# A change to a kernel

A Trainium2 kernel in raw Bass. Each change is traced through the code before it is run; then its result is given, and at the end why.

## The inputs

From the reference program:

~~~python
D_MODEL = 1024
BATCH = 1
SEQ = 256
DEPTH = 2
MIX_WIDTH = D_MODEL
MLA_HEADS = 8
MLA_V = (MIX_WIDTH // 2) // MLA_HEADS
MLA_NOPE = 64
MLA_ROPE = 32
MLA_Q_LORA = D_MODEL // 4
MLA_KV_LORA = D_MODEL // 8
FOX_HEADS = 8
FOX_HEAD_DIM = (MIX_WIDTH // 2) // FOX_HEADS
FOX_W = FOX_HEADS * FOX_HEAD_DIM
IN_SPLITS = (MLA_Q_LORA, MLA_KV_LORA, MLA_ROPE, FOX_W, FOX_W, FOX_W, FOX_HEADS)
IN_COLS = sum(IN_SPLITS)
Q_BLOCK = 128
ROPE_THETA = 10000.0
D_FF = D_MODEL * 7 // 2
N_EXPERTS = 8
TOP_K = 2
EPS = 1e-6
DEPTH_2 = 1
HEAD_DIM = 64
RWKV_HEADS = 8
RWKV_DIM = RWKV_HEADS * HEAD_DIM
LORA_W = 64
LORA_A = 64
LORA_G = 128
RWKV_COLS = 3 * RWKV_DIM + LORA_W + LORA_A + LORA_G
ATTN_PATTERNS = ((128, 1), (512, 4), (2048, 16))
ATTN_HEADS_PER_GROUP = 4
ATTN_HEADS = ATTN_HEADS_PER_GROUP * len(ATTN_PATTERNS)
ATTN_DIM = ATTN_HEADS * HEAD_DIM
ATTN_COLS = 3 * ATTN_DIM
ATTN_OUT_DIM = ATTN_HEADS_PER_GROUP * HEAD_DIM
ROT_DIM = HEAD_DIM // 4
ROPE_THETA_2 = 500000.0
def setup_inputs(seed=0):
    out = dict(first_inputs(seed))
    for name, value in second_inputs(seed + 1).items():
        if name != "x":
            out[name + "_2"] = value
    return out
def setup_inputs(seed=0):
    import zlib
    import numpy as np
    out = dict(_drawn_inputs(seed))
    spreads = {}
    factors = {'q_norm_g': 3.171,
     'norm1_g_2': 2.999,
     'a_gate0_2': 2.722,
     'gn_w_2': 25.458,
     'gn_b_2': 22.396,
     'q_norm_g_2': 6.99,
     'k_norm_g_2': 8.0,
     'b_merge_2': 6.474,
     'b_router_group_2': 33.715,
     'b_router_expert_2': 38.968,
     'norm2_g_2': 7.449}
    for name, (base, spread) in spreads.items():
        noise = np.random.default_rng([zlib.crc32(name.encode()), seed]).standard_normal(out[name].shape)
        drawn = base * np.exp(spread * noise) if base else spread * noise
        out[name] = jnp.asarray(drawn.astype(out[name].dtype))
    for name, factor in factors.items():
        out[name] = (out[name] * factor).astype(out[name].dtype)
    return out
~~~

## The kernel

This version passes the check below. Parts that the changes do not touch are left out, as marked.

~~~python
import itertools
from contextlib import ExitStack, nullcontext
import numpy as np
import concourse.bass as bass
from concourse import mybir
ALU = mybir.AluOpType
ACT = mybir.ActivationFunctionType
F32 = mybir.dt.float32
I32 = mybir.dt.int32
AX = mybir.AxisListType.X
P = 128
D = 1024
DT = D // P
T = 256
TT = T // P
# ... lines 16 to 22 left out
C = 64
# ... lines 24 to 31 left out
    at, out = 0, {}
# ... lines 33 to 39 left out
    at, out = 0, {}
# ... lines 41 to 61 left out
    def at(self, n):
        return self.sem, n + self.base
# ... lines 64 to 91 left out
        at = turn * self.n + (self.first + j)
# ... lines 93 to 118 left out
        at = self.starts[j % len(self.starts)]
# ... lines 120 to 140 left out
        at = (self.turned + turn) * (16 * self.per) + 16 * (j // len(self.arrived) + 1)
# ... lines 142 to 145 left out
SHARED = {"mixed_ready": "hidden_ready", "lora_done": "chain_done", "lora_out": "mid_out", "inputs_ready": "max_ready",
          "g_done": "z_done", "g_out": "z_out", "keys_ready": "kk_step", "key_squares": "state_out",
          "key_sums": "state_done", "key_roots": "inv_out", "prepared": "forget_step", "bonus_ready": "row_out",
          "bonus_sums": "mask_done", "bonus_out": "mask_out", "rot_out": "turn_out", "outer_ready": "act_step",
          "lora_arrived": "ada_arrived", "tab2_arrived": "x_arrived", "router_arrived": "ada_arrived"}
class Core:
    def __init__(self, nc, ctx, dram):
# ... lines 153 to 169 left out
        self.router = {"router1": sb("router1_w", [P, DT, 8])[:, :, :],
                       "router2": spare[:, 0:DT * 36].rearrange("p (t e) -> p t e", t=DT)}
# ... lines 172 to 274 left out
        at = 0
# ... lines 276 to 279 left out
        k, at = self.k, 0
# ... lines 281 to 333 left out
    S = k.counter
# ... lines 335 to 606 left out
def dve_angles(k, link, cos, sin, a, r, freq):
# ... lines 608 to 612 left out
    parts = (6.28125, 0.0019350051879882812, 2 * np.pi - 6.28125 - 0.0019350051879882812)
    for part in parts:
# ... lines 615 to 619 left out
def causal_attention(k, kinds, prob, pT, sums, oT):
    nc = k.nc
    S = k.counter
# ... lines 623 to 625 left out
    prob_ready, turn_done, turn_out = S("prob_ready"), S("turn_done"), S("turn_out")
# ... lines 627 to 632 left out
    with nc.Block() as block:
        @block.tensor
        def _(pe):
# ... lines 636 to 647 left out
            def turn(u):
                _, qb, _ = units[u]
                pe.wait_ge(*prob_ready.at(u + 1))
                if u >= 1:
                    pe.wait_ge(*turn_out.at(u))
# ... lines 653 to 657 left out
            def values(u):
                kind, qb, h0 = units[u]
                v = kinds[kind][2]
                pe.wait_ge(*turn_out.at(u + 1))
# ... lines 662 to 680 left out
        def _(act):
# ... lines 682 to 692 left out
            def turned_out(u):
# ... lines 694 to 700 left out
                last.then_inc(*turn_out.up())
# ... lines 702 to 744 left out
    S = k.counter
# ... lines 746 to 844 left out
def stage_route(k, m, norm_gain, shift, norm, loads=None):
    nc = k.nc
    S = k.counter
    E, W, R = m.experts, m.width, m.router_cols
# ... lines 849 to 913 left out
                link(v.tensor_reduce(col("at"), idx, AX, ALU.min))
                link(v.tensor_tensor(hot, iota[:, :, 0:n], col("at").broadcast_to([P, TT, n]), ALU.is_equal))
# ... lines 916 to 939 left out
                v.tensor_scalar(col("at"), col("m1"), 0.0, None, ALU.mult).then_inc(*S("logit_step").up())
            v.tensor_tensor(m.chosen[:, :, :], col("hot1", E), col("hot2", E), ALU.add).then_inc(*S("mask_ready").up())
            dve.wait_ge(*S("exp_done").at(1))
            link(v.tensor_scalar(col("w1"), col("w"), 1.0, None, ALU.add))
            if m.grouped:
                dve.wait_ge(*S("exp_done").at(2))
                link(v.tensor_reduce(col("gs"), col("gl"), AX, ALU.add))
                link(v.tensor_tensor(col("w1"), col("w1"), col("gs"), ALU.mult))
            link(v.reciprocal(col("w1"), col("w1")))
            link(v.tensor_tensor(col("w"), col("w"), col("w1"), ALU.mult))
            link(v.tensor_tensor(col("hot1", E), col("hot1", E), col("w1").broadcast_to([P, TT, E]), ALU.mult))
            link(v.tensor_tensor(col("hot2", E), col("hot2", E), col("w").broadcast_to([P, TT, E]), ALU.mult))
            link(v.tensor_tensor(m.gates[:, :, :], col("hot1", E), col("hot2", E), ALU.add))
            dve.wait_ge(*pe_step.at(2))
            dve.wait_ge(*S("mask_ready").at(1))
            link(v.tensor_tensor(m.place[:, :, :], k.bank[4][:, 0:2 * E].rearrange("p (t e) -> p t e", t=TT),
                                 m.chosen[:, :, :], ALU.mult))
            link(v.tensor_scalar(m.place[:, :, :], m.place[:, :, :], -1.0, None, ALU.add))
            link(v.tensor_reduce(m.fullest[:, 0:1], k.bank[4][:, 2 * E:3 * E], AX, ALU.max))
            link(v.tensor_copy(m.fullest_int[:, :], m.fullest[:, 0:1]))
    k.close()
def pick_slots(k, m, experts, link):
    W, n = m.width, experts.stop - experts.start
    for t in range(TT):
        own = m.pick[:, t, experts.start * W:experts.stop * W].rearrange("p (e w) -> p e w", e=n)
        last = k.nc.vector.tensor_tensor(own, spread(k.t("iota")[:, 0:W], n), spread_last(m.place[:, t, experts], W),
                                         ALU.is_equal)
        if t < TT - 1 or experts.start:
            link(last)
        else:
            last.then_inc(*k.counter("picks_ready").up())
def pick_rest(k, m, first, link):
    pick_slots(k, m, slice(first, m.experts), link)
    k.nc.vector.memset(m.pick[:, :, m.experts * m.width:m.experts * m.width + P], 0.0)\
        .then_inc(*k.counter("picks_ready").up())
def gate_slots(k, m, dve):
    batches = m.experts * m.width // m.block // 4
    for t in range(TT):
        if t > 0 and m.gated[t] is m.gated[0]:
            dve.wait_ge(*k.counter("turn_done").at(t * batches))
        k.nc.vector.tensor_tensor(m.gated[t].rearrange("p (e w) -> p e w", e=m.experts),
                                  m.pick[:, t, 0:m.experts * m.width].rearrange("p (e w) -> p e w", e=m.experts),
                                  spread_last(m.gates[:, t, :], m.width), ALU.mult)\
            .then_inc(*k.counter("mask_ready").up())
def gate_turns(k, m, pe, t, banks):
    B, batches = m.block, m.experts * m.width // m.block // 4
    pe.wait_ge(*k.counter("mask_ready").at(t + 1))
    for b in range(batches):
        n = t * batches + b
        if n >= len(banks):
            pe.wait_ge(*k.counter("turn_out").at(n - len(banks) + 1))
        for i in range(4):
            mm = k.nc.tensor.transpose(banks[n % len(banks)][0:B, i * P:(i + 1) * P],
                                       m.gated[t][:, (4 * b + i) * B:(4 * b + i + 1) * B], k.t("ident"))
        mm.then_inc(*k.counter("turn_done").up())
def gate_out(k, m, act, t, banks):
    B, batches = m.block, m.experts * m.width // m.block // 4
    for b in range(batches):
        n = t * batches + b
        act.wait_ge(*k.counter("turn_done").at(n + 1))
        k.nc.scalar.activation(m.gate_t[0:B, 4 * b:4 * b + 4, t * P:(t + 1) * P],
                               banks[n % len(banks)][0:B, :].rearrange("p (g n) -> p g n", g=4), ACT.Copy)\
            .then_inc(*k.counter("turn_out").up())
def next_round(k, m, link):
    for t in range(TT):
# ... lines 1005 to 1010 stand in the diff
def stage_blocks(k, m, loads, head, later=False, when=None):
    nc = k.nc
    S = k.counter
    W, G = m.width, m.experts
    R = W // TILE
    xg, silu, hidden, turned, y = m.xg, m.silu, m.hidden, m.turned, m.y
    picked, xg_ready = S("picked"), S("xg_ready")
    silu_done, hidden_ready = S("silu_done"), S("hidden_ready")
    flip_done, flip_out = S("flip_done"), S("flip_out")
    y_ready, spread_done, acc_done = S("y_ready"), S("spread_done"), S("acc_done")
    gate_bank, up_bank = k.bank[0:3], k.bank[3:6]
    flip_bank = (k.bank[6], k.bank[7], k.bank[6], k.bank[0], k.bank[1], k.bank[2])
    sum_bank = (k.bank[6][:, 0:T], k.bank[6][:, T:2 * T], k.bank[7][:, 0:T])
    gather_bank, spread_bank = (k.bank[3], k.bank[4]), (k.bank[5], k.bank[4])
    gate_banks = k.bank[6:8]
    looped = when is not None
    span = (WIDE, NARROW)
    parts = (WIDE // P, NARROW // P)
    primed = [hidden_ready, flip_done, acc_done]
    for c in primed:
        c.prime()
    def opened(eng):
        return when(eng) if looped else nullcontext()
    with nc.Block() as block:
        @block.sync
        def _(sp):
            with opened(sp):
                if looped:
                    for j in range(loads.n):
                        loads.load(sp, j)
                    with sp.Fori(1, G) as g:
                        for j in range(loads.n):
                            loads.load(sp, j, g)
                else:
                    for g in range(G):
                        for j in range(RING if g == 0 else 0, loads.n):
                            loads.load(sp, j, g)
                    head(sp)
        @block.tensor
        def _(pe):
            def gather(g, half):
                if not looped and g == 1:
                    pe.wait_ge(*S("picks_ready").at(2))
                for i in range(4):
                    for t in range(TT):
                        mm = nc.tensor.matmul(gather_bank[half][:, i * W:(i + 1) * W],
                                              m.h_tok[:, t, (4 * half + i) * P:(4 * half + i + 1) * P],
                                              m.pick[:, t, bass.ds(g * W, W)] if looped else
                                              m.pick[:, t, g * W:(g + 1) * W],
                                              start=(t == 0), stop=(t == TT - 1))
                mm.then_inc(*picked.up())
            def spread_out(g):
                pe.wait_ge(*y_ready.at(g * 2 + 2))
                for q in range(4):
                    pe.wait_ge(*acc_done.at(g * 4 + max(q - 1, 0)))
                    for i in range(2):
                        mm = nc.tensor.matmul(spread_bank[q % 2][:, i * T:(i + 1) * T],
                                              y[:, (2 * q + i) * P:(2 * q + i + 1) * P],
                                              m.gate_t[0:W, bass.ds(g, 1), :] if looped else
                                              m.gate_t[0:W, g, :], start=True, stop=True)
                    mm.then_inc(*spread_done.up())
            def project(g, first, banks, width, depth=range(DT)):
                for t in depth:
                    w = loads.ready(pe, first + t, g).rearrange("p (i n) -> p i n", i=QUADS)
# ... lines 1075 to 1080 left out
            def flips(g, c):
                for r in range(R):
# ... lines 1083 to 1085 left out
                    for f in range(parts[c]):
# ... lines 1087 to 1089 left out
            def down(g, j):
                c, j0 = (0, 32) if j < 40 else (1, 40)
                w = loads.ready(pe, j, g).rearrange("p (f n) -> p f n", f=2)
                for f2 in range(2):
                    i, f = divmod(2 * (j - j0) + f2, parts[c])
# ... lines 1095 to 1102 left out
            def expert(g):
# ... lines 1104 to 1108 left out
                if not looped and g == 0:
# ... lines 1110 to 1113 left out
                    pe.wait_ge(*S("turn_out").at(4))
# ... lines 1115 to 1132 left out
            with opened(pe):
                if looped:
                    for t in range(TT):
                        gate_turns(k, m, pe, t, gate_banks)
                    pe.wait_ge(*S("turn_out").at(4))
# ... lines 1138 to 1140 left out
                for half in range(2):
                    if looped:
                        for i in range(4):
                            for t in range(TT):
                                mm = nc.tensor.matmul(gather_bank[half][:, i * W:(i + 1) * W],
                                                      m.h_tok[:, t, (4 * half + i) * P:(4 * half + i + 1) * P],
                                                      m.pick[:, t, 0:W], start=(t == 0), stop=(t == TT - 1))
# ... lines 1148 to 1189 left out
        def _(dve):
            v = nc.vector
            def take(g, half):
                dve.wait_ge(*picked.at(g * 2 + (half + 1)))
                v.tensor_copy(xg[:, 4 * half:4 * half + 4, :], gather_bank[half][:, 0:4 * W].rearrange(
# ... lines 1195 to 1201 left out
            def expert(g):
                if not looped and g > 0:
                    collect(g - 1)
                for c in range(2):
# ... lines 1206 to 1211 left out
                    for r in range(R):
                        dve.wait_ge(*flip_done.at(g * 6 + (3 * c + r + 1)))
                        n = parts[c]
# ... lines 1215 to 1259 left out
def stage_lanes(k, m, loads, nxt, later=False, when=lambda eng: nullcontext()):
    nc = k.nc
    S = k.counter
    W = m.width
    lanes, depth, per_proj, per_half = lane_plan(W)
    G = m.experts // lanes
    up_end = 2 * per_proj
    xg, silu, hidden, turned, y = m.xg, m.silu, m.hidden, m.turned, m.y
    picked, xg_ready = S("picked"), S("xg_ready")
    silu_done, hidden_ready = S("silu_done"), S("hidden_ready")
    flip_done, flip_out = S("flip_done"), S("flip_out")
    y_ready, spread_done, acc_done = S("y_ready"), S("spread_done"), S("acc_done")
    gate_bank, up_bank, flip_bank = k.bank[2], k.bank[3], k.bank[2]
    gather_bank, spread_bank = (k.bank[5], k.bank[6]), (k.bank[4], k.bank[7])
    gate_banks = [k.bank[i] for i in (0, 1, 4, 7)]
    first = 0 if later else 1
    turns = G - first
    primed = [hidden_ready, acc_done]
    for c in primed:
        c.prime()
    with nc.Block() as block:
        @block.sync
        def _(sp):
            with when(sp):
                if loads.eager:
                    loads.head(sp)
                loads.rest(sp)
                with sp.Fori(1, G) as g:
                    for j in range(loads.n):
                        loads.load(sp, j, g)
                if nxt is not None:
                    nxt.head(sp)
        @block.tensor
        def _(pe):
            with when(pe):
                def gather(g, half):
                    for i in range(4):
                        for t in range(TT):
                            mm = nc.tensor.matmul(gather_bank[half][:, i * P:(i + 1) * P],
                                                  m.h_tok[:, t, (4 * half + i) * P:(4 * half + i + 1) * P],
                                                  m.pick[:, t, bass.ds(g * P, P)] if not isinstance(g, int) else
                                                  m.pick[:, t, g * P:(g + 1) * P],
                                                  start=(t == 0), stop=(t == TT - 1))
                    mm.then_inc(*picked.up())
                def group(g, gates=False):
                    pe.wait_ge(*xg_ready.at(g * 2 + 2))
                    for j in range(up_end):
                        if gates and j == per_proj:
                            gate_turns(k, m, pe, 0, gate_banks)
                        w = loads.ready(pe, j, g).rearrange("p (t e f) -> p t e f", t=depth, e=lanes)
                        for i in range(depth):
                            t = depth * (j % per_proj) + i
                            for e in range(lanes):
                                own = slice(e * W, (e + 1) * W)
                                mm = nc.tensor.matmul((gate_bank if j < per_proj else up_bank)[own, :], xg[:, t, own],
                                                      w[:, i, e, :], start=(t == 0), stop=(t == DT - 1))
                        mm.then_inc(loads.ring.used, 1)
                    if gates:
                        gate_turns(k, m, pe, 1, gate_banks)
                        pe.wait_ge(*S("picks_ready").at(2))
                    gather(g + 1, 0)
                    pe.wait_ge(*hidden_ready.at(g + 1))
                    for f in range(4):
                        mm = nc.tensor.transpose(flip_bank[:, f * P:(f + 1) * P], hidden[:, f * P:(f + 1) * P],
                                                 k.t("ident"))
                    mm.then_inc(*flip_done.up())
# ... lines 1326 to 1332 stand in the diff
                        for i in range(depth):
                            f = depth * (j % per_half) + i
                            for e in range(lanes):
                                own = slice(e * W, (e + 1) * W)
                                mm = nc.tensor.matmul(k.bank[half][own, :], turned[:, f, own], w[:, i, e, :],
                                                      start=(f == 0), stop=(f == 3))
                        mm.then_inc(loads.ring.used, 1)
                    for q in range(4):
                        if q % 2 == 0:
                            pe.wait_ge(*y_ready.at(g * 2 + (q // 2 + 1)))
                        pe.wait_ge(*acc_done.at(g * 4 + max(q - 1, 0)))
                        for i in range(2):
                            mm = nc.tensor.matmul(spread_bank[q % 2][:, i * T:(i + 1) * T],
                                                  y[:, (2 * q + i) * P:(2 * q + i + 1) * P],
                                                  m.gate_t[:, g if isinstance(g, int) else bass.ds(g, 1), :],
                                              start=True, stop=True)
                        mm.then_inc(*spread_done.up())
# ... lines 1350 to 1356 stand in the diff
                gather(0, 0)
                gather(0, 1)
                if not later:
                    group(0, True)
                with pe.Fori(first, G) as g:
                    group(g)
                picked.count += 2 * (turns - 1)
                spread_done.count += 4 * (turns - 1)
                flip_done.repeat(1, turns)
        @block.scalar
        def _(act):
            with when(act):
                def group(g):
                    act.wait_ge(*loads.done(per_proj - 1, g))
                    act.wait_ge(*hidden_ready.at(g))
                    nc.scalar.activation(silu[:, :], gate_bank[:, :], ACT.Silu).then_inc(*silu_done.up())
                if later:
                    for t in range(TT):
                        gate_out(k, m, act, t, gate_banks)
                else:
                    group(0)
                    for t in range(TT):
                        gate_out(k, m, act, t, gate_banks)
                with act.Fori(first, G) as g:
                    group(g)
                silu_done.repeat(1, turns)
        @block.vector
        def _(dve):
            with when(dve):
                v = nc.vector
                def take(g, half):
                    dve.wait_ge(*picked.at(g * 2 + (half + 1)))
                    v.tensor_copy(xg[:, 4 * half:4 * half + 4, :],
                                  gather_bank[half][:, :].rearrange("p (t n) -> p t n", t=4)).then_inc(*xg_ready.up())
                for i, c in enumerate(primed):
                    nc.vector.memset(m.mark[:, i:i + 1], 0.0).then_inc(c.sem, 1)
                link = linker(dve, S("dve_step"))
                def group(g):
                    dve.wait_ge(*loads.done(up_end - 1, g))
                    dve.wait_ge(*silu_done.at(g + 1))
                    v.tensor_tensor(hidden[:, :], silu[:, :], up_bank[:, :], ALU.mult).then_inc(*hidden_ready.up())
                    take(g + 1, 0)
                    dve.wait_ge(*flip_done.at(g + 1))
                    v.tensor_copy(turned[:, :, :], flip_bank[:, :].rearrange("p (f n) -> p f n", f=4))\
                        .then_inc(*flip_out.up())
                    take(g + 1, 1)
                    for half in range(2):
                        dve.wait_ge(*loads.done(up_end + (half + 1) * per_half - 1, g))
                        v.tensor_copy(y[:, half * 512:(half + 1) * 512], k.bank[half][:, :]).then_inc(*y_ready.up())
                    for q in range(4):
                        dve.wait_ge(*spread_done.at(g * 4 + (q + 1)))
                        v.tensor_tensor(m.acc[:, 2 * q:2 * q + 2, :],
                                        spread_bank[q % 2][:, :].rearrange("p (t n) -> p t n", t=2),
                                        m.acc[:, 2 * q:2 * q + 2, :], ALU.add).then_inc(*acc_done.up())
                if later:
                    next_round(k, m, link)
                pick_slots(k, m, slice(0, lanes), link)
                if later:
                    pick_rest(k, m, lanes, link)
                    gate_slots(k, m, dve)
                take(0, 0)
                take(0, 1)
                if not later:
                    pick_rest(k, m, lanes, link)
                    gate_slots(k, m, dve)
# ... lines 1422 to 1430 left out
class Mixture:
    def __init__(self, k, ctx, name, experts, width, router_name, router_cols, grouped):
        self.name = name
        self.experts, self.width = experts, width
        self.router_name, self.router_cols, self.grouped = router_name, router_cols, grouped
        self.block = width if P % width else P
        def sb(n, shape, dt=F32):
            return ctx.enter_context(k.nc.sbuf_tensor(f"{name}_{n}", shape, dt))
        E = experts
        self.chosen, self.gates, self.place = (sb(n, [P, TT, E]) for n in ("chosen", "gates", "place"))
        self.fullest, self.fullest_int = sb("fullest", [P, 1]), sb("fullest_int", [P, 1], I32)
        self.mark = sb("mark", [1, 8])
        self.small = {n: sb(n, [P, TT, E]) for n in ("l", "l2", "hot1", "hot2", "idx")}
        self.small.update({n: sb(n, [P, TT, 1]) for n in ("m0", "m1", "m2", "at", "w", "w1", "gs")})
        self.small.update({n: sb(n, [P, TT, 4]) for n in ("gl", "ghot")})
        self.pick = sb("pick", [P, TT, E * width + P])
        self.gate_t = sb("gate_t", [P, E * width // self.block, T])
        self.h_tok = sb("h_tok", [P, TT, D])
        self.acc = sb("acc", [P, DT, T])
        if self.block == P:
            shared = sb("shared", [P, 2 * D])
            self.xg = shared[:, 0:D].rearrange("p (t n) -> p t n", t=DT)
            self.y = shared[:, D:2 * D]
            self.silu, self.hidden = sb("silu", [P, 512]), sb("hidden", [P, 512])
            self.turned = sb("turned", [P, 4, P])
        else:
            blocks = width // TILE
            self.xg, self.y = sb("xg", [P, DT, width]), sb("y", [width, D])
            self.silu, self.hidden = sb("silu", [P, blocks, WIDE]), sb("hidden", [P, blocks, WIDE])
            self.turned = sb("turned", [P, blocks, (WIDE + NARROW) // P, P])
        spare = k.hT[:, :, :].rearrange("p t n -> p (t n)")
        own = [spare[:, t * E * width:(t + 1) * E * width] for t in range(2048 // (E * width))]
        self.gated = own[0:TT] if len(own) > 1 else own * TT
def stage_wide_mixture(k, m, gain, shift, loads, nxt, residual_gate, norm, nxt_norm):
    nc = k.nc
    stage_route(k, m, gain, shift, norm)
    def head(sp):
        for j in range(nxt.slots):
            sp.wait_ge(*loads.done(32 + j, m.experts - 1))
# ... lines 1470 to 1475 left out
    for r in range(1, -(-T // m.width)):
        again = Pieces(room, [0, SLOT], ring.arrived, ring.used, k.dram["wide"], block_widths(),
                       turned=(r - 1) * m.experts)
# ... lines 1479 to 1497 left out
    S = k.counter
# ... lines 1499 to 1524 left out
HYBRID_RING = 5
# ... lines 1526 to 1528 left out
def stage_hybrid(k, loads, nxt, nxt_norm):
    nc = k.nc
    with ExitStack() as ctx:
# ... lines 1532 to 1537 left out
        tab2, whole, v_back = sb("tab2", [P, 1216]), sb("whole", [P, 8, C]), sb("v_back", [P, 4, T])
# ... lines 1539 to 1556 left out
def hybrid_front(k, loads, rec, gate, qk, v_tok, dilated, tab2, trig):
    nc = k.nc
    S = k.counter
    mixed, g, v_back = rec.mixed, rec.g, rec.v_back
    r, kx, v_ = mixed[:, 0:4, :], mixed[:, 4:8, :], mixed[:, 8:12, :]
    at, bt, rt, kt = rec.at, rec.bt, rec.rt, rec.kt
# ... lines 1563 to 1596 left out
    with nc.Block() as block:
        @block.sync
        def _(sp):
# ... lines 1600 to 1603 left out
            for j in range(HYBRID_RING, ATTN_OUT + HYBRID_RING):
# ... lines 1605 to 1743 left out
        def _(dve):
# ... lines 1745 to 1809 left out
            link(v.tensor_copy(rec.decay_end, rt[:, :, C - 1:T:C]))
# ... lines 1811 to 1840 left out
def hybrid_attention(k, qk, v_tok, dilated, lent, out):
    nc = k.nc
    S = k.counter
# ... lines 1844 to 1850 left out
    turn_done, turn_out, o_done, o_out = S("turn_done"), S("turn_out"), S("o_done"), S("o_out")
    with nc.Block() as block:
        @block.tensor
        def _(pe):
# ... lines 1855 to 1865 left out
            def turn(i):
                pe.wait_ge(*prob_ready.at(i + 1))
                if i >= 1:
                    pe.wait_ge(*turn_out.at(i))
# ... lines 1870 to 1873 left out
            def values(i):
                _, hs = units[i]
                half = head_slice(hs % 2)
                pe.wait_ge(*turn_out.at(i + 1))
# ... lines 1878 to 1895 left out
        def _(act):
# ... lines 1897 to 1900 left out
            def turned_out(i):
# ... lines 1902 to 1908 left out
                last.then_inc(*turn_out.up())
# ... lines 1910 to 1952 left out
def hybrid_merge(k, loads, nxt, branch, src, gate, acc, nxt_norm=None):
    nc = k.nc
    S = k.counter
    kt = 2 if branch else 4
    with nc.Block() as block:
        @block.sync
        def _(sp):
            if branch:
                loads.load(sp, ATTN_OUT + HYBRID_RING)
            else:
                sp.dma_start(k.router["router2"], k.dram["router2"][:, :, :]).then_inc(*S("router_arrived").up(16))
                sp.dma_start(k.router_b, k.dram["router_b"].partition_broadcast(P))\
                    .then_inc(*S("router_arrived").up(16))
                for j in range(ATTN_OUT + HYBRID_RING + 1, loads.n):
# ... lines 1967 to 2030 left out
class Recurrence:
# ... lines 2032 to 2034 left out
        self.at, self.bt, self.rt, self.kt = (k.ring[:, 8 + i, :].rearrange("p (n t) -> p n t", n=8)
                                              for i in range(4))
        self.y, self.bonus, self.v = mixed[:, 0:4, :], mixed[:, 4:8, :], mixed[:, 8:12, :]
        self.decay_end = k.rstd[:, 0, 0:32].rearrange("p (n c) -> p n c", n=8)
    def scan(self, loads):
        k = self.k
        nc = k.nc
        S = k.counter
# ... lines 2043 to 2053 left out
        at, bt, rt, kt = self.at, self.bt, self.rt, self.kt
# ... lines 2055 to 2061 left out
        TAILS = T // C
# ... lines 2063 to 2070 left out
        def masked(i):
            return spread(masks[:, i * C:(i + 1) * C], 8)
        def cut(t, c):
            return t[:, :, c * C:(c + 1) * C]
# ... lines 2075 to 2078 left out
        def values(c):
            def pick(rows, n):
                d, i = n // 4, n % 4
                if d:
                    return self.v_back[rows, i, c * C:(c + 1) * C]
                return self.v[rows, i, c * C:(c + 1) * C]
# ... lines 2085 to 2117 left out
        with nc.Block() as block:
# ... lines 2119 to 2239 left out
            def _(dve):
# ... lines 2241 to 2248 left out
                def tail_state(c):
                    dve.wait_ge(*state_done.at(c + 1))
                    if c < TAILS - 1:
                        v.tensor_tensor(state[(c + 1) % 2], row_bank,
                                        decay_end[:, :, c:c + 1].broadcast_to([P, 8, C]), ALU.mult)\
# ... lines 2254 to 2257 left out
                    first, second = slice(c * C, (c + 1) * C), slice(T - (c + 1) * C, T - c * C)
# ... lines 2259 to 2274 left out
                        closing = closes(p, level - 1)
                        if level < LEVELS - 1:
                            for s in range(2):
                                dve.wait_ge(*chain_done.at(chain(p, level, 0, s)))
                                v.tensor_tensor(low[s], whole[s], masked(7 + level), ALU.mult).then_inc(*inv_out.up())
                        if closing == 0:
                            tail_state(0)
                        for s in range(2):
                            dve.wait_ge(*chain_done.at(chain(p, level, 1, s)))
                            v.tensor_tensor(inv[2 * p + s], inv[2 * p + s], b_bank[s], ALU.add).then_inc(*inv_out.up())
                            if level < LEVELS - 1:
                                dve.wait_ge(*chain_done.at(chain(p, level, 2, s)))
                                v.tensor_tensor(inv_t[s], inv_t[s], c_bank[s], ALU.add).then_inc(*inv_out.up())
                        if closing == 1:
                            tail_state(1)
                        for i in fills(p, level):
                            fill(p, i)
                for c in range(2, TAILS):
                    tail_state(c)
        k.close()
    def finish(self):
        k, y, g = self.k, self.y, self.g
        nc = k.nc
        S = k.counter
        sq, root = (k.ring[:, 8 + i, 0:1024].rearrange("p (n t) -> p n t", n=4) for i in range(2))
        pair = [slice(0, 2), slice(2, 4)]
        sums = [k.bank[i][:, :].rearrange("p (t n) -> p t n", t=2) for i in range(4)]
        with nc.Block() as block:
            @block.tensor
            def _(pe):
                for i in range(2):
                    mm = nc.tensor.matmul(sums[i], k.t("heads2"), y[:, pair[i], :], start=True, stop=True)
                mm.then_inc(*S("sums_ready").up())
                pe.wait_ge(*S("squares_ready").at(1))
                for i in range(2):
                    mm = nc.tensor.matmul(sums[2 + i], k.t("heads2"), sq[:, pair[i], :], start=True, stop=True)
                mm.then_inc(*S("sums_ready").up())
            @block.scalar
            def _(act):
                act.wait_ge(*S("h_ready").at(1))
                nc.scalar.activation(sq, y, ACT.Square).then_inc(*S("squares_ready").up())
                act.wait_ge(*S("var_ready").at(1))
                nc.scalar.activation(root, root, ACT.Sqrt).then_inc(*S("root_ready").up())
            @block.vector
            def _(dve):
                v = nc.vector
                link = linker(dve, S("dve_step"))
                dve.wait_ge(*S("sums_ready").at(1))
                for i in range(2):
                    last = v.scalar_tensor_tensor(y[:, pair[i], :], sums[i], -1.0 / HD, y[:, pair[i], :], ALU.mult,
                                                  ALU.add)
                last.then_inc(*S("h_ready").up())
                dve.wait_ge(*S("sums_ready").at(2))
                for i in range(2):
                    link(v.tensor_scalar(root[:, pair[i], :], sums[2 + i], 1.0 / HD, 64e-5, ALU.mult, ALU.add))
                v.reciprocal(root, root).then_inc(*S("var_ready").up())
                dve.wait_ge(*S("root_ready").at(1))
                link(v.tensor_tensor(y, y, root, ALU.mult))
                for t in range(4):
                    link(v.tensor_scalar(y[:, t, :], y[:, t, :], k.v("gn_w", t), k.v("gn_b", t), ALU.mult, ALU.add))
                link(v.tensor_tensor(y, y, self.bonus, ALU.add))
                link(v.tensor_tensor(y, y, g[:, :, :], ALU.mult))
        k.close()
RUN = None
def program(nc, dram, out):
# ... lines 2340 to 2346 stand in the diff
                loads[name] = Loads(k.weights, n, ring, turns)
                if name == "ada":
                    k.weights.skipped += 48 - ADA_FIRST
            else:
                k.weights.skipped += n * turns
        names = list(loads)
        wide_arrived = [ctx.enter_context(nc.semaphore(f"wide_arrived{i}")) for i in range(23)]
        widths = block_widths()
        starts = [(end - width) % (RING * SLOT) for end, width in zip(itertools.accumulate(widths), widths)]
        wide = Pieces(k.ring[:, :, :].rearrange("p s n -> p (s n)"), starts, wide_arrived,
                      ctx.enter_context(nc.semaphore("wide_used")), dram["wide"], widths, follows=loads["mix1"])
        def after(name):
            if name == "mix1":
                return wide
            at = names.index(name) + 1
            return loads[names[at]] if at < len(names) else Loads(k.weights, 0)
        late = k.new_ring("late_slot", [k.ring[:, p, :] for p in range(10, RING)])
        late.skipped = ADA_FIRST
        late_ada = Loads(late, ADA_LATE, RING - 10)
        stage_setup(k, loads["ada"], after("ada"), late_ada)
        norms = {name: StreamNorm(k, k.bank[b]) for name, b in (
            ("mix0", 0), ("dense", 5), ("mix1", 4), ("moe1", 5), ("hybrid", 0), ("moe2", 0))}
        stage_mixer(k, 0, loads["mix0"], after("mix0"), norms["mix0"], norms["dense"], late_ada)
        stage_dense(k, 0, loads["dense"], after("dense"), norms["dense"], norms["mix1"])
        stage_mixer(k, 1, loads["mix1"], after("mix1"), norms["mix1"], norms["moe1"])
        with ExitStack() as stage:
            m = Mixture(k, stage, "moe1", 8, 96, "router1", 8, False)
            stage_wide_mixture(k, m, k.amp[:, 1, 1, :], k.mod[:, 1, 24:32], wide, loads["hybrid"],
                               k.mod[:, 1, 40:48], norms["moe1"], norms["hybrid"])
        if "hybrid" in loads:
# ... lines 2377 to 2383 stand in the diff
            def _(sp):
                sp.dma_start(out[:, :, :], k.xT[:, :, :]).then_inc(*k.counter("out").up(16))
                sp.wait_ge(*k.counter("out").at(16))
def columns(a, rows=P):
    a = np.asarray(a).reshape(-1)
    n = -(-a.size // P)
    out = np.zeros((n * P,), a.dtype)
    out[:a.size] = a
    return out.reshape(n, P).T
def slots_of(w):
    K, M = w.shape
    return w.reshape(K // P, P, M // T, T).transpose(2, 1, 0, 3).reshape(M // T, P, SLOT)
def ffn_slots(gate, up, down, chunks_per_group):
    E, _, F = gate.shape
    n = F // T
    g, u = (w.reshape(E, DT, P, n, T).transpose(0, 3, 2, 1, 4).reshape(E * n, P, SLOT) for w in (gate, up))
    d = down.reshape(E, n, 2, P, D).transpose(0, 1, 3, 2, 4).reshape(E * n, P, SLOT)
    kinds = {"gate": g, "up": u, "down": d}
    order = chunk_order(chunks_per_group)
    return [(kinds[kind], base + c) for base in range(0, E * n, chunks_per_group) for kind, c in order]
def lane_slots(gate, up, down, width):
    E, _, F = gate.shape
    lanes, depth, per_proj, per_half = lane_plan(width)
    n = E // lanes
    g, u = (w.reshape(n, lanes, per_proj, depth, P, F).transpose(0, 2, 4, 3, 1, 5).reshape(n, per_proj, P, SLOT)
            for w in (gate, up))
    d = down.reshape(n, lanes, per_half, depth, P, 2, 512).transpose(0, 5, 2, 4, 3, 1, 6)\
        .reshape(n, 2 * per_half, P, SLOT)
    return [(kind[group], i) for group in range(n) for kind in (g, u, d) for i in range(kind.shape[1])]
def block_pieces(gate, up, down):
    E = gate.shape[0]
    wide = QUADS * WIDE
    out = np.empty((E, P * FFN_CHUNKS * 3 * SLOT), np.float32)
    for e in range(E):
        g, u = gate[e].reshape(DT, P, -1), up[e].reshape(DT, P, -1)
        pieces = [g[:, :, :wide], u[:, :, :wide], g[:, :, wide:], u[:, :, wide:],
                  down[e].reshape(-1, 2, P, D).transpose(0, 2, 1, 3)]
        np.concatenate([p.reshape(-1) for p in pieces], out=out[e])
    return out
def tables():
    t = np.zeros((P, NTAB), np.float32)
    p = np.arange(P)
    t[:, TAB["ident"]] = np.eye(P)
    t[:, TAB["ones"]] = 1
    t[:, TAB["heads2"]] = (p[:, None] // HD == p[None, :] // HD)
    t[:, TAB["tri"]] = (p[:, None] <= p[None, :])
    rot1 = np.zeros((P, P), np.float32)
    for i in range(16):
        rot1[64 + 16 + i, 64 + i] = -1
        rot1[64 + i, 64 + 16 + i] = 1
    t[:, TAB["rot1"]] = rot1
    rot2 = np.zeros((P, P), np.float32)
    for h in (0, HD):
        for i in range(8):
            rot2[h + 8 + i, h + i] = -1
            rot2[h + i, h + 8 + i] = 1
    t[:, TAB["rot2"]] = rot2
    f1 = np.float32(10000.0) ** (-np.arange(16, dtype=np.float32) / np.float32(16))
    t[64:96, TAB["freq1"].start] = np.tile(f1, 2)
    f2 = np.float32(500000.0) ** (-(np.arange(8, dtype=np.float32) * np.float32(2.0 / 16)))
    t[:, TAB["freq2"].start] = 0
    for h in (0, HD):
        t[h:h + 16, TAB["freq2"].start] = np.tile(f2, 2)
    t[:, TAB["causal"]] = np.where(p[None, :] <= p[:, None], 0, NEG)
    t[:, TAB["iota"]] = p[None, :]
    t[:, TAB["eps"]] = EPS
    return t
def recurrence_tables():
    t = np.zeros((P, 1216), np.float32)
    s, u = np.arange(C)[:, None], np.arange(C)[None, :]
    for i in range(6):
        b = 1 << i
        upper = (s // (2 * b) == u // (2 * b)) & (s // b % 2 == 0) & (u // b % 2 == 1)
        t[:, i * C:(i + 1) * C] = np.tile(upper, (2, 1))
        t[:, (6 + i) * C:(7 + i) * C] = np.tile(upper.T, (2, 1))
    t[:, STRICT] = np.tile(s < u, (2, 1))
    t[:, INCL] = np.tile(s <= u, (2, 1))
    t[:, UNIT] = np.tile(s == u, (2, 1))
    t[:, RESET] = (np.arange(T) % C != 0)
    return t
def kernel(**inputs):
    import concourse.bacc as bacc
    from concourse.bass_utils import run_bass_kernel_spmd
    x = {n: np.asarray(a) for n, a in inputs.items()}
    vec = np.zeros((P, NVEC), np.float32)
    def put(name, a):
        cols = columns(a)
        vec[:, VEC[name]] = cols
    for l in range(2):
        for name, key in (("ada_b", "ada_b"), ("attn_g", "attn_norm_g"), ("ffn_g", "ffn_norm_g"),
                          ("q_g", "q_norm_g"), ("kv_g", "kv_norm_g"), ("mla_g", "mla_out_g"),
                          ("fox_g", "fox_out_g"), ("forget_b", "fox_forget_b")):
            put(f"{name}{l}", x[key][l])
    for name, key in (("final_g", "final_norm_g"), ("norm1", "norm1_g_2"), ("norm2", "norm2_g_2"),
                      ("mu_prev", "mu_prev_2"), ("mu_next", "mu_next_2"), ("decay0", "w_decay0_2"),
                      ("gate0", "a_gate0_2"), ("k_k", "k_k_2"), ("k_a", "k_a_2"), ("r_k", "r_k_2"),
                      ("gn_w", "gn_w_2"), ("gn_b", "gn_b_2"), ("b_merge", "b_merge_2")):
        put(name, x[key])
    for name, key in (("qn_g", "q_norm_g_2"), ("kn_g", "k_norm_g_2")):
        put(name, np.tile(x[key].reshape(-1), 2))
    parts = []
    def add(slots):
        parts.extend((slots, i) for i in range(len(slots)))
    for l in range(2):
        add(x["ada_w"][l].T.reshape(24, 2, P, D).transpose(0, 2, 1, 3).reshape(24, P, SLOT))
    def mixer(l):
        w = x["w_in"][l]
        cut = np.cumsum([256, 128, 32, 512, 512, 512, 8])
        cq, ckv, kr, fq, fk, fv, fl = np.split(w, cut[:-1], axis=1)
        misc = np.zeros((D, P), w.dtype)
        misc[:, 0:8] = fl
        misc[:, 64:96] = kr
        add(slots_of(np.concatenate([cq, ckv, misc, fq, fk, fv], axis=1)))
        uq = np.zeros((P, 2, HEADS, P), w.dtype)
        uq[:, :, :, 0:96] = x["w_uq"][l].reshape(2, P, HEADS, 96).transpose(1, 0, 2, 3)
        add(uq.reshape(1, P, SLOT))
        ukv = x["w_ukv"][l].reshape(P, HEADS, 2, HD).transpose(0, 2, 1, 3).reshape(P, 1024)
        add(np.concatenate([ukv, np.zeros_like(ukv)], axis=1).reshape(1, P, SLOT))
        add(slots_of(x["w_o"][l]))
    mixer(0)
    parts.extend(ffn_slots(x["dense_w_gate"], x["dense_w_up"], x["dense_w_down"], FFN_CHUNKS))
    mixer(1)
    more_parts(x, add, parts)
    stream = np.empty((len(parts), P, SLOT), np.float32)
    for i, (a, j) in enumerate(parts):
        stream[i] = a[j]
    arrays = {
        "stream": stream, "vec": vec, "tab": tables(), "c_row": x["c"].reshape(D),
        "xT": np.ascontiguousarray(x["x"][0].T.reshape(DT, P, T).transpose(1, 0, 2)),
        "pos1": x["positions"].reshape(T), "pos2": x["positions_2"].reshape(T),
    }
    arrays.update(more_arrays(x))
    nc = bacc.Bacc("TRN2", target_bir_lowering=False, num_devices=1)
    dram = {n: nc.dram_tensor(n, a.shape, mybir.dt.from_np(a.dtype), kind="ExternalInput").ap()
            for n, a in arrays.items()}
    out = nc.dram_tensor("out", (P, DT, T), F32, kind="ExternalOutput").ap()
    program(nc, dram, out)
    got = run_bass_kernel_spmd(nc, [arrays], core_ids=[0]).results[0]["out"]
    return np.ascontiguousarray(got.transpose(2, 1, 0).reshape(1, T, D))
def more_parts(x, add, parts):
    w = slots_of(x["w_in_2"][0])
    add(w[[U_TILES[n] // 2 for n in range(0, NU, 2)] + list(range(NU // 2, len(w)))])
# ... lines 2526 to 2532 stand in the diff
    lora = np.zeros((P, SLOT), np.float32)
    for d in range(2):
        lora[0:64, d * 512:(d + 1) * 512] = x["w_decay_up_2"][0, d]
        lora[64:128, d * 512:(d + 1) * 512] = x["a_gate_up_2"][0, d]
    lora[:, 1024:1536] = x["g_up_2"][0]
    q, key = np.arange(T)[:, None], np.arange(T)[None, :]
    windows = (abs(q - key) <= 64, (q - key) % 4 == 0, (q - key) % 16 == 0)
    dilated = np.stack([np.where(w, 0, NEG) for w in windows], 1).reshape(TT, P, 3 * T).transpose(1, 0, 2)
    return {"wide": block_pieces(x["moe_w_gate"][0], x["moe_w_up"][0], x["moe_w_down"][0]),
            "lora": lora, "tab2": recurrence_tables(), "dilated": np.ascontiguousarray(dilated, np.float32), "router1": router(x["router_w"][0]),
            "router2": router(np.concatenate([x["w_router_group_2"][0], x["w_router_expert_2"][0]], axis=1)),
            "router_b": np.concatenate([x["b_router_group_2"][0], x["b_router_expert_2"][0]])}
~~~

## The check

Each version is built for the chip and then run in the instruction-level simulator with its race detector on. The run must end, and the outputs must be finite and agree with the reference within bounds. A version can fail by a data race, a semaphore race, a deadlock, NaN or inf, wrong values, a read of memory that it has not written, or a refusal by the build. The simulator fills memory that was never written with NaN and refuses most reads of bytes that still belong to an earlier tile.

## Change 1, to the kernel above

~~~diff
--- before.py
+++ after.py
@@ -1005,6 +1005,7 @@
         link(k.nc.vector.tensor_scalar(m.place[:, t, :], m.place[:, t, :], -float(m.width), None, ALU.add))
 TILE = 32
 QUADS = P // TILE
+QUAD_SLOTS = 32
 WIDE, NARROW = 512, 384
 def block_widths():
     return [QUADS * WIDE] * 16 + [QUADS * NARROW] * 16 + [SLOT] * 14
@@ -1326,7 +1327,7 @@
                     gather(g + 1, 1)
                     pe.wait_ge(*flip_out.at(g + 1))
                     if gates:
-                        pe.wait_ge(*S("turn_out").at(8))
+                        pe.wait_ge(*S("turn_out").at(TT * (m.experts * W // P // 4)))
                     for j in range(2 * per_half):
                         w = loads.ready(pe, up_end + j, g).rearrange("p (t e f) -> p t e f", t=depth, e=lanes)
                         half = j // per_half
@@ -1350,7 +1351,7 @@
                 if later:
                     for t in range(TT):
                         gate_turns(k, m, pe, t, gate_banks)
-                    pe.wait_ge(*S("turn_out").at(8))
+                    pe.wait_ge(*S("turn_out").at(TT * (m.experts * W // P // 4)))
                     pe.wait_ge(*S("picks_ready").at(2))
                 else:
                     pe.wait_ge(*S("picks_ready").at(1))
@@ -2340,7 +2341,7 @@
     with ExitStack() as ctx:
         k = Core(nc, ctx, dram)
         plan = [("ada", ADA_FIRST, RING, 1), ("mix0", 14, RING, 1), ("dense", 42, RING, 1), ("mix1", 14, RING, 1),
-                ("hybrid", 31, HYBRID_RING, 1), ("moe2", 12, 12, 16)]
+                ("hybrid", 31, HYBRID_RING, 1), ("moe2", 24, 12, 8)]
         loads = {}
         for name, n, ring, turns in plan:
             if RUN is None or name in RUN:
@@ -2377,7 +2378,7 @@
             stage_hybrid(k, loads["hybrid"], after("hybrid"), norms["moe2"])
         if "moe2" in loads:
             with ExitStack() as stage:
-                m = Mixture(k, stage, "moe2", 32, C, "router2", 36, True)
+                m = Mixture(k, stage, "moe2", 32, QUAD_SLOTS, "router2", 36, True)
                 stage_mixture(k, m, k.v("norm2"), None, loads["moe2"], after("moe2"), None, norms["moe2"])
         with nc.Block() as block:
             @block.sync
@@ -2526,7 +2527,7 @@
     add(x["w_attn_out_2"][0].reshape(1, 2, P, D).transpose(0, 2, 1, 3).reshape(1, P, SLOT))
     add(x["w_rwkv_out_2"][0].reshape(4, P, 2, 512).transpose(2, 1, 0, 3).reshape(2, P, SLOT))
     add(slots_of(x["w_out_2"][0]))
-    parts.extend(lane_slots(x["w_gate_2"][0], x["w_up_2"][0], x["w_down_2"][0], C))
+    parts.extend(lane_slots(x["w_gate_2"][0], x["w_up_2"][0], x["w_down_2"][0], QUAD_SLOTS))
 def more_arrays(x):
     def router(w):
         return np.ascontiguousarray(w.reshape(DT, P, -1).transpose(1, 0, 2))
~~~

### Trace

1. Hunks in order.
 - Adds `QUAD_SLOTS = 32`.
 - Two PE waits on `turn_out` change from 8 to `TT * (m.experts * W // P // 4)`.
 - The plan entry for moe2 becomes 24 loads per turn, ring 12, 8 turns.
 - `Mixture` moe2 takes width 32, which reshapes `pick`, `gate_t` and `gated`.
 - `lane_slots` packs weights for width 32.

2. Weight volume. Four lanes of 32 give G = 32/4 = 8. One projection of four experts is 4·1024·512 = 2,097,152 floats; a slot holds 128·2048 = 262,144, so 8 slots. Gate, up and down make 24. Also 24·8 = 192 = 12·16, so the stream length is unchanged. The consistent plan is lanes 4, depth 1, per_proj 8, per_half 4. `lane_plan` is left out, but packer and consumer both call it, and a depth of 1 fits `"p (t e f) -> p t e f"`: 1·4·512 = 2048.

3. Packing against use. `w.reshape(n, lanes, per_proj, depth, P, F)` is (8,4,8,1,128,512); after the transpose a slot is P, depth, lane, F. PE j=0 uses t=0, j=7 uses t=7, and j=8 starts up with t=0. Down reshapes to (8,4,4,1,128,2,512); half 0 uses loads 16 to 19 and half 1 loads 20 to 23, with f = 0..3. `start=(f == 0)` and `stop=(f == 3)` match.

4. Are four output strips legal? `own` starts at 0, 32, 64 and 96, with K = 128 and M = 32. The Trainium skill's TensorE page allows column tiles at those starts. Does one lane's `start=True` clear another's partial sum in bank 2 or 3? The PSUM page clears by bank and 32-partition quadrant, so each lane clears only its own. All lanes use the same full row span, so the different-row-tile collision does not arise. `used` sits on the last lane; the TensorE page says matmuls complete in program order.

5. Gate transposes. `block` is 128 because `P % 32` is 0, and batches = 32·32//128//4 = 2. Round 0: t=0 gives n=0,1 on banks 0,1; t=1 gives n=2,3 on banks 4,7. `n >= len(banks)` never holds, and no bank is reused. `gate_out` raises `turn_out` to 4, exactly the new wait, 2·2 = 4. The down matmuls into banks 0 and 1 and spreads into 4 and 7 follow that wait. For `later`, the same count precedes `gather(0, 0)`. The old 8 would never arrive; both printed waits changed.

6. Gate staging. 2048//1024 = 2, so `gated` is two separate halves of `hT`, not one buffer twice. The `is` test is false and the `turn_done` wait disappears. Does DVE overwrite t=0 while PE reads it? Columns 1024:2048 are disjoint from 0:1024. PE waits `mask_ready` at t+1 before each half, so each is written before reading.

7. Indices. `pick` is 1024+128 wide. `gather(0)` reads 0:128, `gather(4)` 512:640, and the final lookahead `gather(8)` reads 1024:1152, zeroed by `pick_rest`. `pick_slots` on experts 0..3 increments `picks_ready` once; the memset makes 2. `gate_t` has 8 blocks; b=0,1 fill 0:8, and g ends at 7. `xg` stays [P, 8, 128]. `iota[:, 0:32]` exists. `pick` and `gate_t` shrink.

8. Fewer slots: are tokens dropped? `next_round` subtracts `m.width`, so round r covers places 32r to 32r+31. Covering T=256 takes 8 rounds rather than 4. The wide stage derives its rounds as `-(-T // m.width)`; the body of `stage_mixture` is left out, so its count cannot be checked.

9. Ring. A turn now passes each of 12 slots twice. The printed `at = turn * self.n + (self.first + j)` gives turn 0 0..23, turn 3 72..95 and turn 7 168..191, relative to `first`. 24 is a multiple of 12, so j keeps its slot across turns. SP issues `head`, `rest`, then all j per turn; PE consumes the same order and raises `used` 24 times per group. The arrival arithmetic and `rest` are left out; nothing printed shows a clash.

10. Cross-engine group. ACT waits `loads.done(per_proj - 1, g)`, DVE `loads.done(up_end - 1, g)` and halves 19 and 23; all derive from the plan. In group 0, PE at j=8 waits for gate masks, which DVE makes after both takes without needing PE's up results. ACT's Silu needs only j=7, then drains the transposes. No cycle appears.

11. Weighing: the printed geometry, counts and packing all close. The riskiest new access is the second pass over each ring slot within a turn, supported by the linear `at` line and 24 divisible by 12; the unseen arrival code and round count are the remaining doubt. The forecast is a pass.

Verdict before the run: it passes the check (chance of passing: 75 in 100).

### Result

The version passed the check. It also gave the right result on a Trainium2 chip.

## Why change 1 passed

A near version deadlocked:

~~~text
DeadlockException: Deadlock detected!
simulate(): machine quiescent with 11 timeline(s) still parked — deadlock:
  The program has branches, so an instruction said to be still to come may never run.
  Core 0: PE is stuck at I-19852 (EventSemaphore, just before kernel.py:1338): turn_out (Sem170) is 38 and must be >= 42. Everything found on this core that adds to it has run; DVE I-16172 (TensorTensor, kernel.py:1837) is the last in program order.
[cut]
~~~

From that version to this one:

~~~diff
--- before.py
+++ after.py
@@ -1328,5 +1328,5 @@
                     pe.wait_ge(*flip_out.at(g + 1))
                     if gates:
-                        pe.wait_ge(*S("turn_out").at(8))
+                        pe.wait_ge(*S("turn_out").at(TT * (m.experts * W // P // 4)))
                     for j in range(2 * per_half):
                         w = loads.ready(pe, up_end + j, g).rearrange("p (t e f) -> p t e f", t=depth, e=lanes)
@@ -1352,5 +1352,5 @@
                     for t in range(TT):
                         gate_turns(k, m, pe, t, gate_banks)
-                    pe.wait_ge(*S("turn_out").at(8))
+                    pe.wait_ge(*S("turn_out").at(TT * (m.experts * W // P // 4)))
                     pe.wait_ge(*S("picks_ready").at(2))
                 else:
~~~

The place most easily broken was the wait for drained gate transposes. `gate_turns` and `gate_out` run `m.experts * m.width // m.block // 4` batches per t. With 32 experts of width 32 and block 128 that is 2, so the two t give 4 increments of `turn_out`. At width 64 it was 4 per t, hence the old 8. `TT * (m.experts * W // P // 4)` now also gives 4.

The near version differs only in keeping `at(8)`. Its message shows 38 against 42. Since `at` returns `n + self.base`, 42 means a base of 34, and 38 is exactly that base plus the 4 increments available. PE parks just before an instruction which, counted along the printed hunk, is the down-projection matmul behind the `if gates:` wait, so the first round hung. The matching wait in the later round had the same excess; not run.

The deciding rule comes from the code and the message: a wait may not ask for more increments than its producer makes. The count must not fall short either: the down matmuls write banks 0 and 1 and the spreads banks 4 and 7, all used by the gate transposes.

The four 32-column strips are legal because the TensorE page of the Trainium skill puts column tiles at 0, 32, 64 and 96, and the PSUM page confines each `start` clear to its bank and quadrants.

The trace in hindsight. The forecast was right. Step 5 decided it: 4 increments of `turn_out`, wait of 4, and the old 8 never reached; the near run's 38 against 42 agrees.

Step 10 is false where it says "ACT's Silu needs only j=7": the code also has `act.wait_ge(*hidden_ready.at(g))` before that activation. For group 0 DVE's memset of `m.mark` raises that primed counter early, so the conclusion stands.

Step 2 inferred the output of `lane_plan` from the packing, step 8 left the round count open, and step 9 left the ring's arrival arithmetic open; all rest on left-out lines. The pass settles them for these inputs: the plan and the ring worked, and whatever rounds the tokens needed were run.

To carry over. When a block width changes, recount every literal semaphore wait against the loop that increments it: here the drained gate batches halve from 8 to 4, in the first round's wait and the later round's alike.
